# A change to a kernel

A Trainium2 kernel in Tile. Each change is traced through the code before it is run; then its result is given, and at the end why.

## The inputs

From the reference program:

~~~python
D_MODEL = 1024
BATCH = 1
SEQ = 1024
DEPTH = 1
D_MIX = D_MODEL
D_GM = D_MIX // 4
D_RG = D_MIX // 2
D_FT = D_MIX - D_GM - D_RG
GM_HEADS = 4
GM_HEAD_DIM = D_GM // GM_HEADS
GM_CHUNK = 128
RG_HEADS = 8
RG_HEAD_DIM = D_RG // RG_HEADS
RG_CONV = 4
RG_CONV_LEFT = 2
RG_C = 8.0
FT_GROUPS = 4
FT_GROUP_DIM = D_FT // FT_GROUPS
D_FF = 4 * D_MODEL
D_IN = 2 * D_GM + 2 * D_RG + D_FT
SPLITS = (D_GM, 2 * D_GM, 2 * D_GM + D_RG, 2 * D_GM + 2 * D_RG)
EPS = 1e-6
kernel_name = "hybrid_gmlp_rglru_fnet_encoder"
_drawn_inputs = setup_inputs
def setup_inputs(seed: int = 0) -> dict:
    key = jax.random.key(seed)
    ks = jax.random.split(key, 26)
    f32 = jnp.float32
    def nrm(k, shape, scale):
        return jax.random.normal(k, shape, f32) * scale
    def gain(k, shape):
        return 1.0 + 0.05 * jax.random.normal(k, shape, f32)
    u = jax.random.uniform(ks[17], (DEPTH, 2, RG_HEADS, RG_HEAD_DIM), f32, minval=0.9, maxval=0.999)
    a_base = u ** (1.0 / RG_C)
    rg_lam = jnp.log(a_base) - jnp.log1p(-a_base)
    return {
        "x": nrm(ks[0], (BATCH, SEQ, D_MODEL), 1.0),
        "c": nrm(ks[1], (BATCH, D_MODEL), 1.0),
        "w_ada": nrm(ks[2], (DEPTH, D_MODEL, 6 * D_MODEL), 0.5 * D_MODEL ** -0.5),
        "b_ada": nrm(ks[3], (DEPTH, 6 * D_MODEL), 0.01),
        "g_pre_mix": gain(ks[4], (DEPTH, D_MODEL)),
        "g_post_mix": gain(ks[5], (DEPTH, D_MODEL)),
        "w_in": nrm(ks[6], (DEPTH, D_MODEL, D_IN), D_MODEL ** -0.5),
        "gm_ln_g": gain(ks[7], (DEPTH, D_GM)),
        "gm_ln_b": nrm(ks[8], (DEPTH, D_GM), 0.01),
        "gm_w_s": nrm(ks[9], (DEPTH, GM_HEADS, GM_CHUNK, GM_CHUNK), GM_CHUNK ** -0.5),
        "gm_b_s": gain(ks[10], (DEPTH, GM_HEADS, GM_CHUNK)),
        "rg_conv_w": nrm(ks[11], (DEPTH, RG_CONV, D_RG), RG_CONV ** -0.5),
        "rg_conv_b": nrm(ks[12], (DEPTH, D_RG), 0.01),
        "rg_w_a": nrm(ks[13], (DEPTH, 2, RG_HEADS, RG_HEAD_DIM, RG_HEAD_DIM), RG_HEAD_DIM ** -0.5),
        "rg_b_a": nrm(ks[14], (DEPTH, 2, RG_HEADS, RG_HEAD_DIM), 0.01),
        "rg_w_x": nrm(ks[15], (DEPTH, 2, RG_HEADS, RG_HEAD_DIM, RG_HEAD_DIM), RG_HEAD_DIM ** -0.5),
        "rg_b_x": nrm(ks[16], (DEPTH, 2, RG_HEADS, RG_HEAD_DIM), 0.01),
        "rg_lam": rg_lam,
        "ft_w": nrm(ks[18], (DEPTH, FT_GROUPS, FT_GROUP_DIM, FT_GROUP_DIM), FT_GROUP_DIM ** -0.5),
        "ft_b": nrm(ks[19], (DEPTH, FT_GROUPS, FT_GROUP_DIM), 0.01),
        "g_mix_out": gain(ks[20], (DEPTH, D_MIX)),
        "w_out": nrm(ks[21], (DEPTH, D_MIX, D_MODEL), D_MIX ** -0.5),
        "g_pre_ff": gain(ks[22], (DEPTH, D_MODEL)),
        "g_post_ff": gain(ks[23], (DEPTH, D_MODEL)),
        "w_ff1": nrm(ks[24], (DEPTH, D_MODEL, D_FF), D_MODEL ** -0.5),
        "w_ff2": nrm(ks[25], (DEPTH, D_FF, D_MODEL), D_FF ** -0.5),
    }
def setup_inputs(seed=0):
    import zlib
    import numpy as np
    out = dict(_drawn_inputs(seed))
    spreads = {}
    factors = {'b_ada': 3.545,
     'g_pre_mix': 3.517,
     'g_post_mix': 3.531,
     'gm_ln_g': 33.548,
     'gm_ln_b': 64.0,
     'gm_b_s': 33.654,
     'rg_conv_b': 8.0,
     'rg_b_a': 64.0,
     'rg_b_x': 63.607,
     'ft_b': 39.466,
     'g_mix_out': 3.935,
     'g_pre_ff': 3.621,
     'g_post_ff': 3.984}
    for name, (base, spread) in spreads.items():
        noise = np.random.default_rng([zlib.crc32(name.encode()), seed]).standard_normal(out[name].shape)
        drawn = base * np.exp(spread * noise) if base else spread * noise
        out[name] = __import__('jax').numpy.asarray(drawn.astype(out[name].dtype))
    for name, factor in factors.items():
        out[name] = (out[name] * factor).astype(out[name].dtype)
    return out
~~~

## The kernel

This version passes the check below. Parts that the changes do not touch are left out, as marked.

~~~python
from contextlib import nullcontext
import concourse.bass as bass
import concourse.tile as tile
from concourse import mybir
from concourse._compat import with_exitstack
F32 = mybir.dt.float32
F32R = mybir.dt.float32r
AF = mybir.ActivationFunctionType
ALU = mybir.AluOpType
PSUM = bass.MemoryType.PSUM
MUL, ADD, SUB = ALU.mult, ALU.add, ALU.subtract
D = 1024
S = 1024
DFF = 4096
NK = 8
EPS = 1e-6
HALF = ((0, 512), (512, 1024))
PV = {}
_n = 0
for _name, _w in (("b_ada", 48), ("g_pre_mix", 8), ("g_post_mix", 8), ("g_pre_ff", 8), ("g_post_ff", 8),
                  ("g_mix_out", 8), ("conv_w", 16), ("conv_b", 4), ("b_a", 8), ("b_x", 8), ("lam", 8),
                  ("ft_b", 2), ("ln_g", 2), ("ln_b", 2)):
    PV[_name] = (_n, _w)
    _n += _w
NPV = _n
@with_exitstack
def trunk(ctx, tc, xT, c, pv, ident, w_ada, w_k, w_in, w_v, gates, k1, k2, k3, gmft, w_out, w_ff1, w_ff2, out):
    nc = tc.nc
    const = ctx.enter_context(tc.tile_pool(name="const", bufs=1))
    pool = ctx.enter_context(tc.tile_pool(name="pool", bufs=20))
    psum = ctx.enter_context(tc.tile_pool(name="psum", bufs=8, space=PSUM))
    dram = ctx.enter_context(tc.tile_pool(name="dram", bufs=1, space=bass.MemoryType.DRAM))
    V, A, G, T = nc.vector, nc.scalar, nc.gpsimd, nc.tensor
    def tt(name, dt=F32, n=1024):
        return pool.tile([128, n], dt, tag="t", name=name)
    def th(name, dt=F32, n=512):
        return pool.tile([128, n], dt, tag="h", name=name, bufs=7)
    def pb(name="pb"):
        return psum.tile([128, 512], F32, tag="b", name=name)
    def pa(name="pa"):
        return [pb(name), pb(name)]
    def act2(out, ps, func, **kw):
        for h, (a, b) in enumerate(HALF):
            A.activation(out=out[:, a:b], in_=ps[h], func=func, **kw)
    def ctile(name, n, dt=F32, bufs=1):
        return const.tile([128, n], dt, name=name, tag=name, bufs=bufs)
    pvt = ctile("pvt", NPV)
    idt = ctile("idt", 128)
    ones = ctile("ones", 128)
    eps = ctile("eps", 1)
    mod = ctile("mod", 48)
    ab = ctile("ab", 56)
    sp = ctile("sp", 64)
    HL = const.tile([128, 8, 2, 1024], F32R, name="HL", tag="HL")
    big = const.tile([128, 8, 1024], F32, name="big", tag="big")
    x1d = dram.tile([8, 128, 1024], F32, name="x1d", tag="x1d")
    a1, b1, a2, b2, g1, g2, bp1 = (ab[:, i * 8:i * 8 + 8] for i in range(7))
    def col(name, i, n=1):
        a = PV[name][0] + i
        return pvt[:, a:a + n]
    clock = [0.0]
    tasks = []
    busy = [False]
    class Task:
        def __init__(self, gen, delay):
            self.gen, self.at, self.done = gen, clock[0] + delay, False
            tasks.append(self)
        def step(self):
            busy[0] = True
            try:
                self.at = clock[0] + (next(self.gen) or 0.0)
            except StopIteration:
                self.done = True
                tasks.remove(self)
            busy[0] = False
    def spawn(gen, delay=0.0):
        return Task(gen, delay)
    def pump():
        if busy[0]:
            return
        n = 0
        while n < 64:
            due = [t for t in tasks if t.at <= clock[0]]
            if not due:
                return
            min(due, key=lambda t: t.at).step()
            n += 1
    def join(*ts):
        for t in ts:
            while not t.done:
                t.step()
    pe = [None]
    def behind():
        return tc.issue_after(pe[0]) if pe[0] is not None else nullcontext()
    def mm(o, w, x, start, stop, more=False):
        pe[0] = T.matmul(o, w, x, start=start, stop=stop, skip_group_check=more).ins
        n = 1
        for d in o.shape[1:]:
            n *= d
        clock[0] += n / 2400.0 * (4 if w.dtype == F32 else 1)
    def mm3(outs, wh, wl, xs, start, stop, more=False):
        n = len(outs)
        for i in range(n):
            mm(outs[i], wh, xs[i][0], start, False, more)
        for i in range(n):
            mm(outs[i], wh, xs[i][1], False, False, more)
        for i in range(n):
            mm(outs[i], wl, xs[i][0], False, stop, more)
        pump()
    def load(src, n=1024, name="raw", tag="r"):
        r = pool.tile([128, n], F32, tag=tag, name=name, bufs={"r": 4}.get(tag))
        nc.sync.dma_start(out=r, in_=src)
        return r
    def split(src, n=1024, hi=None, lo=None, eng=None):
        hi = tt("hi", F32R, n) if hi is None else hi
        lo = tt("lo", F32R, n) if lo is None else lo
        A.copy(hi, src)
        (eng or V).tensor_tensor(out=lo, in0=src, in1=hi, op=SUB)
        return hi, lo
    wlist = []
    for m in (0, 1, 4, 5):
        wlist.append((("in", m), w_in[m], G))
    for i in range(2):
        wlist.append((("v", i), w_v[i], G))
    for m in (6, 7):
        wlist.append((("in", m), w_in[m], G))
    KO = (6, 7, 0, 1, 2, 3, 4, 5)
    for k in KO:
        wlist.append((("out", k), w_out[k], G))
    for f in range(4):
        wlist.append((("1", f), w_ff1[f], V))
    for b in (0, 1):
        for f in (2 * b, 2 * b + 1):
            wlist.append((("2", f), w_ff2[f], V))
    for f in (30, 31):
        wlist.append((("2", f), w_ff2[f], V))
    windex = {key: i for i, (key, _, _) in enumerate(wlist)}
    wtile, wpos = {}, [0]
    def prep_to(i):
        while wpos[0] <= min(i, len(wlist) - 1):
            key, src, eng = wlist[wpos[0]]
            wtile[key] = split(load(src, tag="r"), eng=eng)
            wpos[0] += 1
    def want(key, ahead=2):
        prep_to(windex[key] + ahead)
        return wtile[key]
    def hx(k, a, b):
        return HL[:, k, 0, a:b], HL[:, k, 1, a:b]
    def rstd(ss, n, dst, w=512):
        c = w // 128
        with behind():
            for i in range(c):
                mm(dst[:, i:i + 1], ss[:, i * 128:(i + 1) * 128], ones[:, 0:1], True, True)
        sd = ctile("sd", 8, bufs=4)
        dg = ctile("dg", 512)
        A.activation(out=sd[:, 0:c], in_=dst[:, 0:c], func=AF.Sqrt, scale=1.0 / n, bias=eps)
        V.reciprocal(sd[:, 4:4 + c], sd[:, 0:c])
        V.tensor_tensor(out=dg[:, 0:w].rearrange("p (i j) -> p i j", i=c),
                        in0=idt.unsqueeze(1).to_broadcast([128, c, 128]),
                        in1=sd[:, 4:4 + c].unsqueeze(2).to_broadcast([128, c, 128]), op=MUL)
        yield 2.6
        with behind():
            mm(dst[:, 0:w], ones, dg[:, 0:w], True, True)
    def run(gen):
        for _ in gen:
            pass
    nc.sync.dma_start(out=pvt, in_=pv)
    cond = tt("cond")
    nc.sync.dma_start(out=cond, in_=c)
    G.memset(ones, 1.0)
    G.memset(eps, EPS)
    def load_x(hh, m):
        a, b = HALF[hh]
        nc.sync.dma_start(out=big[:, m:m + 2, a:b], in_=xT[m:m + 2, :, a:b].rearrange("m p s -> p m s"))
    for m in range(0, 8, 2):
        load_x(0, m)
        if m == 0:
            nc.sync.dma_start(out=idt, in_=ident)
    sg = tt("sg")
    A.activation(out=sg, in_=cond, func=AF.Tanh, scale=0.5)
    V.tensor_scalar(out=sg, in0=sg, scalar1=1.0, scalar2=0.5, op0=ADD, op1=MUL)
    V.tensor_tensor(out=cond, in0=cond, in1=sg, op=MUL)
    def xsum(hh, m, ss, eng):
        a, b = HALF[hh]
        for k in (m, m + 1):
            if k == 0:
                A.activation(out=ss, in_=big[:, k, a:b], func=AF.Square)
                continue
            sq = th("sq")
            A.activation(out=sq, in_=big[:, k, a:b], func=AF.Square)
            eng.tensor_tensor(out=ss, in0=ss, in1=sq, op=ADD)
    wr, ar, wka, wkb = {}, {}, {}, {}
    def stage_load(k):
        wr[k] = load(w_k[k], 768, "wkr", "r")
        ar[k] = (load(w_ada[8 + k], tag="t"), load(w_ada[k], tag="t"))
    def stage_mod(k):
        r1, r0 = ar.pop(k)
        G.tensor_tensor(out=r0, in0=r0, in1=cond, op=MUL)
        V.scalar_tensor_tensor(out=r1, in0=r1, scalar=1.0, in1=cond, op0=MUL, op1=MUL,
                               accum_out=mod[:, 8 + k:9 + k])
        V.scalar_tensor_tensor(out=a1[:, k:k + 1], in0=mod[:, 8 + k:9 + k], scalar=bp1[:, k:k + 1],
                               in1=col("g_pre_mix", k), op0=ADD, op1=MUL)
        raw = wr.pop(k)
        if k % 2 == 0:
            wka[k // 2] = tt("wka", F32R)
        wa, wb = wka[k // 2], tt("wkb", F32R)
        o = (k % 2) * 512
        split(raw[:, 0:256], 256, wa[:, o:o + 256], wa[:, o + 256:o + 512])
        split(raw[:, 256:768], 512, wb[:, 0:512], wb[:, 512:1024])
        wkb[k] = wb
        A.activation(out=r0, in_=r0, func=AF.Copy, accum_out=mod[:, k:k + 1])
        V.tensor_scalar(out=b1[:, k:k + 1], in0=mod[:, k:k + 1], scalar1=col("b_ada", k), scalar2=None, op0=ADD)
    def stage_h(k, hh, rx):
        a, b = HALF[hh]
        xk = big[:, k, a:b]
        V.scalar_tensor_tensor(out=xk, in0=xk, scalar=a1[:, k:k + 1], in1=rx[hh], op0=MUL, op1=MUL)
        A.activation(out=HL[:, k, 0, a:b], in_=xk, func=AF.Identity, bias=b1[:, k:k + 1])
        V.scalar_tensor_tensor(out=HL[:, k, 1, a:b], in0=xk, scalar=b1[:, k:k + 1], in1=HL[:, k, 0, a:b],
                               op0=ADD, op1=SUB)
    def kw(k, m):
        if m < 2:
            o = (k % 2) * 512 + m * 128
            return wka[k // 2][:, o:o + 128], wka[k // 2][:, o + 256:o + 384]
        o = (m - 2) * 128
        return wkb[k][:, o:o + 128], wkb[k][:, o + 512:o + 640]
    def stage_mm(k, hh, ps, ms):
        for m in ms:
            mm3([ps[m]], *kw(k, m), [hx(k, *HALF[hh])], k == 0, k == 7)
    rx = pa("rx")
    ss0 = th("ss")
    for m in range(0, 8, 2):
        xsum(0, m, ss0, V)
    stage_load(0)
    stage_load(1)
    V.tensor_scalar(out=bp1, in0=col("b_ada", 8, 8), scalar1=1.0, scalar2=None, op0=ADD)
    run(rstd(ss0, D, rx[0]))
    stage_mod(0)
    stage_h(0, 0, rx)
    stage_load(2)
    stage_mod(1)
    ss1 = th("ss")
    ps = [pb("zk%d" % i) for i in range(6)]
    def evac_z(m, ps, hh, eng):
        a, b = HALF[hh]
        src = ps[m]
        if eng is A:
            A.copy(big[:, 2 + m, a:b], src)
        else:
            V.tensor_copy(big[:, 2 + m, a:b], src)
    for k in range(8):
        stage_mm(k, 0, ps, range(6))
# ... lines 252 to 261 left out
        if k == 6:
            run(rstd(ss1, D, rx[1]))
    def consts():
        lam = col("lam", 0, 8)
        V.tensor_scalar(out=s0, in0=lam, scalar1=-1.0, scalar2=None, op0=MUL)
        V.tensor_tensor(out=s1, in0=lam, in1=s0, op=ALU.max)
        A.activation(out=s2, in_=s1, func=AF.Exp, scale=-1.0)
        V.tensor_scalar(out=s1, in0=s2, scalar1=2.0, scalar2=None, op0=ADD)
        V.reciprocal(s1, s1)
        V.tensor_tensor(out=s1, in0=s1, in1=s2, op=MUL)
        V.tensor_tensor(out=s2, in0=s1, in1=s1, op=MUL)
        V.tensor_scalar(out=s3, in0=s2, scalar1=2.0 / 19, scalar2=2.0 / 17, op0=MUL, op1=ADD)
        for q in (15, 13, 11, 9, 7, 5, 3, 1):
            V.tensor_tensor(out=s3, in0=s3, in1=s2, op=MUL)
            V.tensor_scalar(out=s3, in0=s3, scalar1=2.0 / q, scalar2=None, op0=ADD)
        V.tensor_tensor(out=s3, in0=s3, in1=s1, op=MUL)
        V.tensor_scalar(out=s0, in0=s0, scalar1=0.0, scalar2=None, op0=ALU.max)
        V.tensor_tensor(out=s3, in0=s3, in1=s0, op=ADD)
        V.tensor_scalar(out=m4, in0=s3, scalar1=-4.0, scalar2=None, op0=MUL)
        V.tensor_scalar(out=p2, in0=s3, scalar1=2.0, scalar2=None, op0=MUL)
        V.tensor_scalar(out=bah, in0=col("b_a", 0, 8), scalar1=0.5, scalar2=None, op0=MUL)
        V.tensor_scalar(out=bxh, in0=col("b_x", 0, 8), scalar1=0.5, scalar2=None, op0=MUL)
# ... lines 284 to 301 left out
    def ada(blk):
        r = load(w_ada[blk], tag="r")
        V.scalar_tensor_tensor(out=r, in0=r, scalar=1.0, in1=cond, op0=MUL, op1=MUL,
                               accum_out=mod[:, blk:blk + 1])
    def vec(dst, blk, gname, one):
        V.tensor_tensor(out=dst, in0=mod[:, blk:blk + 8], in1=col("b_ada", blk, 8), op=ADD)
        if one:
            V.tensor_scalar(out=dst, in0=dst, scalar1=1.0, scalar2=None, op0=ADD)
        if gname:
            V.tensor_tensor(out=dst, in0=dst, in1=col(gname, 0, 8), op=MUL)
    def ada_all():
        for blk in range(16, 48):
            ada(blk)
            yield 2.6
        vec(g1, 16, "g_post_mix", False)
        vec(b2, 24, None, False)
        vec(a2, 32, "g_pre_ff", True)
        vec(g2, 40, "g_post_ff", False)
    def z_mm(m, halves=(0, 1), p=None, ahead=2):
        wh, wl = want(("in", m), ahead)
        p = pa("z") if p is None else p
        for k in range(8):
            cs = slice(k * 128, k * 128 + 128)
            mm3([p[h] for h in halves], wh[:, cs], wl[:, cs],
                [hx(k, *HALF[h]) for h in halves], k == 0, k == 7)
        return p
    xr_t, xs_t = {}, {}
    def conv(t):
        z = big[:, 2 + t, :]
        xr = tt("xr")
        V.tensor_scalar(out=xr, in0=z, scalar1=col("conv_w", 8 + t), scalar2=col("conv_b", t), op0=MUL, op1=ADD)
        for k, (o0, o1, i0, i1) in ((0, (2, 1024, 0, 1022)), (1, (1, 1024, 0, 1023)), (3, (0, 1023, 1, 1024))):
            V.scalar_tensor_tensor(out=xr[:, o0:o1], in0=z[:, i0:i1], scalar=col("conv_w", k * 4 + t),
                                   in1=xr[:, o0:o1], op0=MUL, op1=ADD)
            yield 0.9
        xr_t[t] = xr
        xs_t[t] = split(xr)
    gs_t = {}
    def gate_w(t):
        gr = load(gates[t], 512, "graw")
        gs = tt("gs", F32R)
        split(gr, 512, gs[:, 0:512], gs[:, 512:1024])
        gs_t[t] = gs
    def rg(t):
        gs = gs_t.pop(t)
        xh, xl = xs_t.pop(t)
# ... lines 348 to 387 left out
        G.tensor_tensor(out=st[0][1], in0=st[0][1], in1=st[1][1], op=ADD)
# ... lines 389 to 405 left out
    def ysplit(k, hh):
        a, b = HALF[hh]
        split(big[:, k, a:b], 512, HL[:, k, 0, a:b], HL[:, k, 1, a:b])
# ... lines 409 to 425 left out
    def ft_fold(t):
        z = big[:, 6 + t, :]
        P = tt("pq")
        G.tensor_copy(P[:, 0:513:512], z[:, 0:513:512])
        G.tensor_tensor(out=P[:, 1:512], in0=z[:, 1:512], in1=z[:, 1023:512:-1], op=ADD)
        G.tensor_tensor(out=P[:, 513:1024], in0=z[:, 1:512], in1=z[:, 1023:512:-1], op=SUB)
        q = P[:, 512:1024]
        F = tt("fo")
        G.tensor_tensor(out=F[:, 0:256], in0=P[:, 0:256], in1=P[:, 512:256:-1], op=ADD)
        G.tensor_tensor(out=F[:, 256:512], in0=P[:, 0:256], in1=P[:, 512:256:-1], op=SUB)
        G.memset(F[:, 512:513], 0.0)
        G.tensor_tensor(out=F[:, 513:768], in0=q[:, 1:256], in1=q[:, 511:256:-1], op=SUB)
        G.tensor_tensor(out=F[:, 768:1023], in0=q[:, 1:256], in1=q[:, 511:256:-1], op=ADD)
# ... lines 439 to 443 left out
    def ft_g():
        gt = th("ftg")
        p = pb("gp")
        for t in range(2):
            for i in range(2):
                o = (t * 2 + i) * 128
                mm(p[:, o:o + 128], kt[2][:, 514 + i * 128:642 + i * 128], gm[:, 768 + t * 128:896 + t * 128],
                   True, True)
        A.copy(gt, p)
        return gt
    def ft_a(t, F, ex, gt):
        p = pa("fa")
        for j in range(8):
            o = (t * 2 + j // 4) * 128
            mm(p[j // 4][:, (j % 4) * 128:(j % 4) * 128 + 128], F[:, j * 128:j * 128 + 128], gt[:, o:o + 128], True, True)
            pump()
        q = pb("fx")
        mm(q[:, 0:128], ex, gt[:, t * 256:t * 256 + 128], True, True)
        at, ax = tt("at"), th("ax", F32, 128)
        act2(at, p, AF.Copy)
        A.copy(ax, q[:, 0:128])
        return at, ax
# ... lines 466 to 473 left out
        for dst, pairs in ((Es, ((ba[4], sinE[0]), (ba[5], sinE[1]))),
                           (Ec, ((ba[0], cosE[0]), (ba[1], cosE[1]), (ax, cosE[2]))),
                           (Os, ((ba[6], sinO[0]), (ba[7], sinO[1]))),
                           (Oc, ((ba[2], cosO[0]), (ba[3], cosO[1])))):
# ... lines 478 to 486 left out
        V.scalar_tensor_tensor(out=y[:, 0:513:2], in0=Ec, scalar=b, in1=Es, op0=ADD, op1=SUB)
        V.scalar_tensor_tensor(out=y[:, 514:1024:2], in0=Ec[:, 255:0:-1], scalar=b, in1=Es[:, 255:0:-1], op0=ADD, op1=ADD)
        V.scalar_tensor_tensor(out=y[:, 1:512:2], in0=Oc, scalar=b, in1=Os, op0=ADD, op1=SUB)
        V.scalar_tensor_tensor(out=y[:, 513:1024:2], in0=Oc[:, ::-1], scalar=b, in1=Os[:, ::-1], op0=ADD, op1=ADD)
    def rg_all():
        for t in range(4):
            if t + 1 < 4:
                gate_w(t + 1)
                nxt = conv(t + 1)
            else:
                nxt = iter(())
            for w in rg(t):
                yield w
                next(nxt, None)
            for w in nxt:
                yield w
# ... lines 503 to 519 left out
    F = [ft_fold(t) for t in range(2)]
    for t in range(1):
        act2(big[:, t, :], z_mm(t, ahead=1), AF.Copy)
    FA = [ft_a(t, *F[t], gt) for t in range(2)]
# ... lines 524 to 535 left out
        A.activation(out=big[:, t, :], in_=big[:, t, :], func=AF.Gelu_apprx_tanh)
    for t in range(2):
        A.activation(out=graw[t], in_=graw[t], func=AF.Gelu_apprx_tanh)
        V.tensor_tensor(out=big[:, 2 + t, :], in0=big[:, 2 + t, :], in1=graw[t], op=MUL)
# ... lines 540 to 546 left out
    def vchunk(n):
        return vs[n // 4][:, (n % 4) * 256:(n % 4) * 256 + 256]
    def lnorm():
        for n in range(8):
            V.bn_stats(out=st6[:, n * 6:n * 6 + 6], in_=vchunk(n))
            V.bn_aggr(out=mv[:, n * 2:n * 2 + 2], in_=st6[:, n * 6:n * 6 + 6])
        mv3 = mv.rearrange("p (n k) -> p n k", k=2)
        A.activation(out=rsv[:, 0:8], in_=mv3[:, :, 1], func=AF.Sqrt, bias=eps)
        yield 0.1
        V.reciprocal(rsv[:, 0:8], rsv[:, 0:8])
        V.scalar_tensor_tensor(out=rsv[:, 8:16], in0=mv3[:, :, 0], scalar=-1.0, in1=rsv[:, 0:8], op0=MUL, op1=MUL)
        for n in range(8):
            V.tensor_scalar(out=vchunk(n), in0=vchunk(n), scalar1=rsv[:, n:n + 1], scalar2=rsv[:, 8 + n:9 + n],
                            op0=MUL, op1=ADD)
            yield 0.4
    tln = spawn(lnorm(), 0.0)
    pump()
    tgf = [spawn(norm_group((6, 7), 256), 1.0)]
    def smix():
        tg = th("tg", F32, 256)
        p = pb("rw")
        for h in range(4):
            q = (h % 2) * 64
            mm(p[q:q + 64, (h // 2) * 128:(h // 2) * 128 + 128], ones[:, 0:64], wsT[:, h * 128:h * 128 + 128],
               True, True)
        for t in range(2):
            cs = slice(t * 128, t * 128 + 128)
            V.scalar_tensor_tensor(out=tg[:, cs], in0=p[:, cs], scalar=col("ln_b", t), in1=bsb[:, cs],
                                   op0=MUL, op1=ADD)
        out = []
        for t in range(2):
            p = pa("sp")
            for n in range(8):
                for h in (2 * t, 2 * t + 1):
                    q = (h % 2) * 64
                    mm(p[n // 4][q:q + 64, (n % 4) * 128:(n % 4) * 128 + 128], vchunk(n)[:, h * 64:h * 64 + 64],
                       wsT[:, h * 128:h * 128 + 128], True, True)
                pump()
            s = tt("sg")
            for h, (a, b) in enumerate(HALF):
                V.scalar_tensor_tensor(out=s[:, a:b].rearrange("p (n q) -> p n q", n=4),
                                       in0=p[h].rearrange("p (n q) -> p n q", n=4), scalar=col("ln_g", t),
                                       in1=tg[:, t * 128:t * 128 + 128].unsqueeze(1).to_broadcast([128, 4, 128]),
                                       op0=MUL, op1=ADD)
            out.append(s)
        return out
    def gate(t, p, halves):
        a, b = HALF[halves[0]][0], HALF[halves[-1]][1]
        g = th("gg", F32, b - a)
        for h in halves:
            A.activation(out=g[:, HALF[h][0] - a:HALF[h][1] - a], in_=p[h], func=AF.Gelu_apprx_tanh)
        y = big[:, 2 + t, a:b]
        V.tensor_tensor(out=y, in0=y, in1=g, op=MUL)
    pz = [pa("z"), pa("z")]
    for t in range(2):
        z_mm(6 + t, (0,), pz[t])
        gate(2 + t, pz[t], (0,))
    join(tln)
    sgt = smix()
    for t in range(2):
        V.tensor_tensor(out=big[:, t, :], in0=big[:, t, :], in1=sgt[t], op=MUL)
    tgf.append(spawn(norm_group((0, 1), 256), 2.0))
    def norm_rg(hh):
        a, b = HALF[hh]
        s = th("gss")
        for j, k in enumerate((2, 3, 4, 5)):
            if j == 0:
                A.activation(out=s, in_=big[:, k, a:b], func=AF.Square)
            else:
                q = th("gsq")
                A.activation(out=q, in_=big[:, k, a:b], func=AF.Square)
                V.tensor_tensor(out=s, in0=s, in1=q, op=ADD)
        yield 2.6
        rp = pb("grs")
        yield from rstd(s, 512, rp)
        for k in (2, 3, 4, 5):
            yk = big[:, k, a:b]
            V.scalar_tensor_tensor(out=yk, in0=yk, scalar=col("g_mix_out", k), in1=rp, op0=MUL, op1=MUL)
            ysplit(k, hh)
    tn0 = spawn(norm_rg(0), 0.6)
    for t in range(2):
        z_mm(6 + t, (1,), pz[t])
        gate(2 + t, pz[t], (1,))
    join(*tgf)
    for k in KO[0:4]:
        ysplit(k, 0)
    for k in KO[0:4]:
        ysplit(k, 1)
    tn1 = spawn(norm_rg(1), 0.6)
    osum = {}
    def o_evac(m, hh, p):
        a, b = HALF[hh]
        A.copy(big[:, m, a:b], p)
        if m == 0:
            osum[hh] = th("os")
            A.activation(out=osum[hh], in_=p, func=AF.Square)
        else:
            q = th("oq")
            A.activation(out=q, in_=p, func=AF.Square)
            V.tensor_tensor(out=osum[hh], in0=osum[hh], in1=q, op=ADD)
    def proj(hh, outer, late):
        a, b = HALF[hh]
        n = 4 if outer else 0
        ps = [pb("op%d" % i) for i in range(n)]
        for j, k in enumerate(KO if outer else ()):
            if j == 4:
                join(*late)
            wh, wl = want(("out", k))
            for m in range(n):
                cs = slice(m * 128, m * 128 + 128)
                mm3([ps[m]], wh[:, cs], wl[:, cs], [hx(k, a, b)], j == 0, j == 7)
        for m in range(n):
            o_evac(m, hh, ps[m])
        for m in range(n, 8):
            q = pb("op")
            cs = slice(m * 128, m * 128 + 128)
            for j, k in enumerate(KO):
                wh, wl = wtile["out", k]
                mm3([q], wh[:, cs], wl[:, cs], [hx(k, a, b)], j == 0, j == 7)
            o_evac(m, hh, q)
    def load_half(src, m, hh):
        a, b = HALF[hh]
        xh = pool.tile([128, 512], F32, tag="y", name="xh", bufs=6)
        nc.sync.dma_start(out=xh, in_=src[m][:, a:b])
        return xh
    def resid(hh):
        a, b = HALF[hh]
        r1 = pb("r1")
        yield from rstd(osum[hh], D, r1)
        s = th("xs")
        for m in range(8):
            o = big[:, m, a:b]
            V.scalar_tensor_tensor(out=o, in0=o, scalar=g1[:, m:m + 1], in1=r1, op0=MUL, op1=MUL)
            V.tensor_tensor(out=o, in0=o, in1=load_half(xT, m, hh), op=ADD)
            nc.scalar.dma_start(out=x1d[m][:, a:b], in_=o)
            if m == 0:
                A.activation(out=s, in_=o, func=AF.Square)
            else:
                q = th("xq")
                A.activation(out=q, in_=o, func=AF.Square)
                V.tensor_tensor(out=s, in0=s, in1=q, op=ADD)
            yield 2.1
        yield 2.0
        r2 = pb("r2")
        yield from rstd(s, D, r2)
        for m in range(8):
            o = big[:, m, a:b]
            u = th("u2")
            V.scalar_tensor_tensor(out=u, in0=o, scalar=a2[:, m:m + 1], in1=r2, op0=MUL, op1=MUL)
            A.activation(out=HL[:, m, 0, a:b], in_=u, func=AF.Identity, bias=b2[:, m:m + 1])
            V.scalar_tensor_tensor(out=HL[:, m, 1, a:b], in0=u, scalar=b2[:, m:m + 1], in1=HL[:, m, 0, a:b],
                                   op0=ADD, op1=SUB)
            yield 1.2
    proj(0, True, (tn0,))
    join(tn1, tad)
    tr0 = spawn(resid(0), 0.5)
    proj(1, False, ())
    join(tr0)
    ft = {}
    def ff1(f, halves, ahead=2):
        wh, wl = want(("1", f), ahead)
        p = {h: pb("f1") for h in halves}
        a, b = HALF[halves[0]][0], HALF[halves[-1]][1]
        if len(halves) == 2:
            hi, lo = tt("fh", F32R), tt("fl", F32R)
            for h in halves:
                ft[f, h] = (hi[:, HALF[h][0]:HALF[h][1]], lo[:, HALF[h][0]:HALF[h][1]])
            ft[f] = (hi, lo)
        else:
            hl = tt("fhl", F32R)
            hi, lo = ft[f, halves[0]] = hl[:, 0:512], hl[:, 512:1024]
        for k in range(8):
            cs = slice(k * 128, k * 128 + 128)
            mm3([p[h] for h in halves], wh[:, cs], wl[:, cs],
                [hx(k, *HALF[h]) for h in halves], k == 0, k == 7)
        r = tt("fr", F32, b - a)
        for h in halves:
            A.activation(out=r[:, HALF[h][0] - a:HALF[h][1] - a], in_=p[h], func=AF.Relu)
        A.activation(out=hi, in_=r, func=AF.Square)
        V.tensor_tensor(out=r, in0=r, in1=r, op=MUL)
        V.tensor_tensor(out=lo, in0=r, in1=hi, op=SUB)
    def ff2(b, halves, first, ahead=2):
        fs = (2 * b, 2 * b + 1)
        ws = [want(("2", f), ahead) for f in fs]
        for m in range(8):
            p = {h: pb("f2") for h in halves}
            cs = slice(m * 128, m * 128 + 128)
            for j, f in enumerate(fs):
                mm3([p[h] for h in halves], ws[j][0][:, cs], ws[j][1][:, cs],
                    [ft[f, h] for h in halves], j == 0, j == 1)
            for h in halves:
                acc = big[:, m, HALF[h][0]:HALF[h][1]]
                if first:
                    V.tensor_copy(acc, p[h])
                else:
                    V.tensor_tensor(out=acc, in0=acc, in1=p[h], op=ADD)
    order = [None]
    def hlsplit(raw, eng, name):
        t = tt(name, F32R)
        with tc.issue_after(order[0]) if order[0] is not None else nullcontext():
            order[0] = A.copy(t[:, 0:512], raw).ins
        eng.tensor_tensor(out=t[:, 512:1024], in0=raw, in1=t[:, 0:512], op=SUB)
        return t[:, 0:512], t[:, 512:1024]
    def comb(x, y, op, eng, name):
        t = th(name)
        eng.tensor_tensor(out=t, in0=x, in1=y, op=op)
        return t
    hT = {}
    def h_comb(p):
        def raw(k, h):
            t = th("hr")
            a, b = HALF[h]
            G.tensor_tensor(out=t, in0=HL[:, k, 0, a:b], in1=HL[:, k, 1, a:b], op=ADD)
            return t
        b11, b12 = raw(p, 0), raw(p, 1)
        T1 = comb(b12, b11, SUB, V, "hT")
# ... lines 763 to 769 left out
        hT["M6", p] = hlsplit(T2, V, "hc")
        dst = HL[:, p, 0, 512:1024], HL[:, p, 1, 512:1024]
        A.copy(dst[0], T4)
        V.tensor_tensor(out=dst[1], in0=T4, in1=dst[0], op=SUB)
        hT["M4", p] = dst
        hT["M1", p] = hx(p, 0, 512)
        hT["M2", p] = hx(4 + p, 0, 512)
        hT["M3", p] = hx(4 + p, 512, 1024)
    O1 = ("M1", "M2", "M6", "M5", "M7", "M4", "M3")
    O2 = ("M2", "M1", "M4", "M5", "M7", "M3", "M6")
    class FF1:
        def __init__(self, b):
            self.b, self.S, self.W = b, {}, {}
        def load(self):
            b = self.b
            wa, wb = (load(w_ff1[f]) for f in (2 * b, 2 * b + 1))
            self.a = wa[:, 0:512], wa[:, 512:1024], wb[:, 0:512], wb[:, 512:1024]
        def prep(self, i):
            a11, a12, a21, a22 = self.a
            S, q = self.S, O1[i]
            if q == "M6":
                S[1] = comb(a21, a22, ADD, G, "S1")
                S[2] = comb(S[1], a11, SUB, G, "S2")
            raw = {"M1": lambda: a11, "M2": lambda: a12, "M4": lambda: a22, "M5": lambda: S[1],
                   "M6": lambda: S[2], "M7": lambda: comb(a11, a21, SUB, G, "S3"),
                   "M3": lambda: comb(a12, S[2], SUB, V, "S4")}[q]()
            self.W[q] = hlsplit(raw, G, "wc")
        def step(self, i):
            q = O1[i]
            if i == 0:
                self.y = [pool.tile([128, 512], F32, tag="y", name="y", bufs=6) for _ in range(4)]
            c11, c12, c21, c22 = self.y
            first = q != "M2"
            if first:
                self.p = pb("f1")
                if q == "M5":
                    self.p5 = self.p
            p = self.p
            wh, wl = self.W.pop(q)
            for k in range(4):
                cs = slice(k * 128, k * 128 + 128)
                mm3([p], wh[:, cs], wl[:, cs], [hT[q, k]], first and k == 0, k == 3, not first)
            if q == "M1":
                A.copy(c21, p)
            elif q == "M2":
                A.activation(out=c11, in_=p, func=AF.Relu)
                A.activation(out=c11, in_=c11, func=AF.Square)
            elif q == "M6":
                V.tensor_tensor(out=c21, in0=c21, in1=p, op=ADD)
            elif q == "M5":
                V.tensor_tensor(out=c12, in0=c21, in1=p, op=ADD)
            elif q == "M7":
                V.tensor_tensor(out=c21, in0=c21, in1=p, op=ADD)
                V.tensor_tensor(out=c22, in0=c21, in1=self.p5, op=ADD)
            elif q == "M4":
                V.tensor_tensor(out=c21, in0=c21, in1=p, op=SUB)
                self.act(c21)
            else:
                V.tensor_tensor(out=c12, in0=c12, in1=p, op=ADD)
                self.act(c12)
                self.act(c22)
                ya_t[self.b] = self.y
        def act(self, c):
            A.activation(out=c, in_=c, func=AF.Relu)
            A.activation(out=c, in_=c, func=AF.Square)
    class FF2:
        def __init__(self, b):
            self.b, self.S, self.W, self.X = b, {}, {}, {}
        def load(self):
            b = self.b
            ra, rb = (load(w_ff2[f]) for f in (2 * b, 2 * b + 1))
            self.a = ra[:, 0:512], rb[:, 0:512], ra[:, 512:1024], rb[:, 512:1024]
        def prep(self, i):
            a11, a12, a21, a22 = self.a
            S, q = self.S, O2[i]
            if q == "M5":
                S[1] = comb(a21, a22, ADD, G, "S1")
            if q == "M3":
                S[2] = comb(S[1], a11, SUB, G, "S2")
            raw = {"M1": lambda: a11, "M2": lambda: a12, "M4": lambda: a22, "M5": lambda: S[1],
                   "M6": lambda: S[2], "M7": lambda: comb(a11, a21, SUB, G, "S3"),
                   "M3": lambda: comb(S[2], a12, SUB, V, "S4")}[q]()
            self.W[q] = hlsplit(raw, G, "wc")
        def xprep(self, i):
            b11, b12, b21, b22 = ya_t[self.b]
            S, q = self.S, O2[i]
            if q == "M4":
                S["T1"] = comb(b12, b11, SUB, V, "T1")
                S["T2"] = comb(b22, S["T1"], SUB, V, "T2")
            raw = {"M1": lambda: b11, "M2": lambda: b21, "M3": lambda: b22, "M5": lambda: S["T1"],
                   "M6": lambda: S["T2"], "M4": lambda: comb(S["T2"], b21, SUB, V, "T4"),
                   "M7": lambda: comb(b22, b12, SUB, V, "T3")}[q]()
            self.X[q] = hlsplit(raw, V, "xc")
        def step(self, i):
            q = O2[i]
            first = q not in ("M1", "M5", "M3")
            if first:
                self.p = [pb("f2") for _ in range(4)]
            ps = self.p
            wh, wl = self.W.pop(q)
            x = self.X.pop(q)
            for m in range(4):
                cs = slice(m * 128, m * 128 + 128)
                mm3([ps[m]], wh[:, cs], wl[:, cs], [x], first, True, not first)
            for m in range(4):
                acc, op = {"M2": (big[:, 4 + m, 0:512], SUB), "M1": (big[:, m, 0:512], ADD),
                           "M4": (big[:, 4 + m, 0:512], SUB), "M5": (big[:, 4 + m, 512:1024], ADD),
                           "M7": (big[:, 4 + m, 0:512], ADD), "M3": (big[:, m, 512:1024], ADD),
                           "M6": (big[:, 4 + m, 0:512], ADD)}[q]
                V.tensor_tensor(out=acc, in0=acc, in1=ps[m], op=op)
    ya_t = {}
    def last(b, lo, hi):
        fs = (2 * b, 2 * b + 1)
        ws = [want(("2", f)) for f in fs]
        n = hi - lo
        sm = th("fs", F32, n)
        for m in range(8):
            p = pb("f3")[:, 0:n]
            cs = slice(m * 128, m * 128 + 128)
            for j, f in enumerate(fs):
                mm3([p], ws[j][0][:, cs], ws[j][1][:, cs], [(ft[f][0][:, lo:hi], ft[f][1][:, lo:hi])], j == 0, j == 1)
            acc = big[:, m, lo:hi]
            V.tensor_tensor(out=acc, in0=acc, in1=p, op=ADD)
            if m == 0:
                A.activation(out=sm, in_=acc, func=AF.Square)
            else:
                q = th("fq", F32, n)
                A.activation(out=q, in_=acc, func=AF.Square)
                V.tensor_tensor(out=sm, in0=sm, in1=q, op=ADD)
        return sm
    def finish(sm, lo, hi):
        n = hi - lo
        xin = []
        for m in range(0, 8, 2):
            xh = tt("xh", F32, 2 * n).rearrange("p (m s) -> p m s", m=2)
            nc.sync.dma_start(out=xh, in_=x1d[m:m + 2, :, lo:hi].rearrange("m p s -> p m s"))
            xin.append(xh)
        r = pb("r3")
        yield from rstd(sm, D, r, n)
        for m in range(8):
            o = big[:, m, lo:hi]
            V.scalar_tensor_tensor(out=o, in0=o, scalar=g2[:, m:m + 1], in1=r[:, 0:n], op0=MUL, op1=MUL)
            (G if m % 3 == 1 else V).tensor_tensor(out=o, in0=o, in1=xin[m // 2][:, m % 2, :], op=ADD)
            if m % 2 == 1:
                nc.sync.dma_start(out=out[m - 1:m + 1, :, lo:hi].rearrange("m p s -> p m s"),
                                  in_=big[:, m - 1:m + 1, lo:hi])
            yield 0.9
    tr1 = spawn(resid(1), 0.5)
    for f in range(4):
        ff1(f, (0,), min(2, 3 - f))
    ff2(0, (0,), True, 1)
    ff2(1, (0,), False, 0)
    join(tr1)
    def h_all():
        for p in range(4):
            h_comb(p)
            yield 4.0
    B0 = 2
    b1s = {b: FF1(b) for b in range(B0, 16)}
    b2s = {b: FF2(b) for b in range(B0, 15)}
    b1s[B0].load()
    for f in range(4):
        ff1(f, (1,))
    th_ = spawn(h_all(), 0.0)
    ff2(0, (1,), True)
    ff2(1, (1,), False)
    join(th_)
    for m in range(4):
        V.tensor_tensor(out=big[:, m, 512:1024], in0=big[:, 4 + m, 512:1024], in1=big[:, m, 512:1024], op=SUB)
        V.tensor_tensor(out=big[:, 4 + m, 512:1024], in0=big[:, 4 + m, 512:1024], in1=big[:, 4 + m, 0:512], op=SUB)
        V.tensor_tensor(out=big[:, 4 + m, 0:512], in0=big[:, 4 + m, 0:512], in1=big[:, m, 0:512], op=SUB)
    OFF, LEAD, XLEAD, LOAD = 3.0, 4.0, 3.0, 8.0
    ev = []
    for b in range(B0, 16):
        t0 = 14.0 * (b - B0)
        if b > B0:
            ev.append((t0 - LOAD, b1s[b].load, ()))
        for i in range(7):
            ev.append((t0 + 2 * i - LEAD, b1s[b].prep, (i,)))
            ev.append((t0 + 2 * i, b1s[b].step, (i,)))
        if b < 15:
            t0 += 14.0 + OFF
            ev.append((t0 - LOAD, b2s[b].load, ()))
            for i in range(7):
                ev.append((t0 + 2 * i - LEAD, b2s[b].prep, (i,)))
                ev.append((t0 + 2 * i - XLEAD, b2s[b].xprep, (i,)))
                ev.append((t0 + 2 * i, b2s[b].step, (i,)))
    for _, fn, args in sorted(ev, key=lambda e: e[0]):
        fn(*args)
    for j, f in enumerate((30, 31)):
        hi, lo = tt("fh", F32R), tt("fl", F32R)
        for h, (a, b) in enumerate(HALF):
            split(ya_t[15][2 * j + h], 512, hi[:, a:b], lo[:, a:b])
        ft[f] = (hi, lo)
    for m in range(4):
        V.tensor_tensor(out=big[:, 4 + m, 0:512], in0=big[:, 4 + m, 0:512], in1=big[:, m, 0:512], op=ADD)
    for m in range(4):
        G.tensor_tensor(out=big[:, 4 + m, 512:1024], in0=big[:, 4 + m, 512:1024], in1=big[:, 4 + m, 0:512], op=ADD)
        G.tensor_tensor(out=big[:, m, 512:1024], in0=big[:, 4 + m, 512:1024], in1=big[:, m, 512:1024], op=SUB)
    tf = None
    for lo, hi in ((0, 512), (512, 768), (768, 1024)):
        sm = last(15, lo, hi)
        if tf is not None:
            join(tf)
        tf = spawn(finish(sm, lo, hi), 0.6)
    join(tf)
def _layout(inp):
    import numpy as np
    f = lambda n: np.asarray(inp[n])
    cols = lambda v: v.reshape(-1, 128).T
    dt = f("x").dtype
    pv = np.concatenate([
        cols(f("b_ada")[0]), cols(f("g_pre_mix")[0]), cols(f("g_post_mix")[0]), cols(f("g_pre_ff")[0]),
        cols(f("g_post_ff")[0]), cols(f("g_mix_out")[0]), cols(f("rg_conv_w")[0].reshape(-1)),
        cols(f("rg_conv_b")[0]), cols(f("rg_b_a")[0].reshape(-1)), cols(f("rg_b_x")[0].reshape(-1)),
        cols(f("rg_lam")[0].reshape(-1)), cols(f("ft_b")[0].reshape(-1)), cols(f("gm_ln_g")[0]),
        cols(f("gm_ln_b")[0])], axis=1)
    w_in = f("w_in")[0]
    wi = w_in.reshape(8, 128, 14, 128).transpose(2, 1, 0, 3).reshape(14, 128, 1024)[:8]
    wv = w_in[:, 256:512].reshape(2, 4, 128, 256).transpose(0, 2, 1, 3).reshape(2, 128, 1024)
    gates = np.zeros((4, 128, 2, 2, 128), dt)
    for j, n in enumerate(("rg_w_a", "rg_w_x")):
        w = f(n)[0].reshape(2, 4, 2, 64, 64)
        for e in range(2):
            gates[:, e * 64:e * 64 + 64, :, j, e * 64:e * 64 + 64] = w[:, :, e].transpose(1, 2, 0, 3)
    gates = gates.reshape(4, 128, 512)
    ftw = np.zeros((128, 2, 128), dt)
    w = f("ft_w")[0].reshape(2, 2, 64, 64)
    for e in range(2):
        ftw[e * 64:e * 64 + 64, :, e * 64:e * 64 + 64] = w[:, e].transpose(1, 0, 2)
    bs = np.repeat(f("gm_b_s")[0].reshape(2, 2, 1, 128), 64, axis=2).reshape(2, 128, 128).transpose(1, 0, 2)
    gmft = np.concatenate([f("gm_w_s")[0].transpose(2, 0, 1).reshape(128, 512), bs.reshape(128, 256),
                           ftw.reshape(128, 256)], axis=1)
    tw = 2 * np.pi / S
    t = np.arange(128)[:, None]
    p = np.arange(257)[None, :]
    o = 2 * np.arange(256)[None, :] + 1
    c2 = np.zeros((128, 257))
    c2[0] = 1.0 - 2.0 * (np.arange(257) % 2)
    k1 = np.concatenate([np.cos(tw * (2 * p * t % S)), np.cos(tw * (2 * p * (t + 128) % S)), c2], axis=1)
    u = np.arange(64)
    ang = 2 * np.pi * (u[:, None] * u[None, :] % 64) / 64
    ch = np.zeros((128, 2, 128))
    for e in range(2):
        ch[e * 64:e * 64 + 64, 0, e * 64:e * 64 + 64] = np.cos(ang) / 256
        ch[e * 64:e * 64 + 64, 1, e * 64:e * 64 + 64] = np.sin(ang) / 256
    k2 = np.concatenate([np.sin(tw * (2 * p * t % S)), np.sin(tw * (2 * p * (t + 128) % S)), ch.reshape(128, 256)], axis=1)
    k3 = np.concatenate([np.cos(tw * (o * t % S)), np.cos(tw * (o * (t + 128) % S)),
                         np.sin(tw * (o * (t + 1) % S)), np.sin(tw * (o * (t + 129) % S))], axis=1)
    f32 = np.float32
    return {
        "xT": f("x")[0].T.reshape(8, 128, 1024),
        "c": np.broadcast_to(f("c")[0], (128, 1024)),
        "pv": pv,
        "ident": np.eye(128, dtype=f32),
        "w_ada": f("w_ada")[0].T.reshape(48, 128, 1024),
        "w_k": w_in[:, 1024:].reshape(8, 128, 768),
        "w_in": wi,
        "w_v": wv,
        "gates": gates,
        "k1": k1.astype(f32), "k2": k2.astype(f32), "k3": k3.astype(f32),
        "gmft": gmft,
        "w_out": f("w_out")[0].reshape(8, 128, 1024),
        "w_ff1": f("w_ff1")[0].reshape(8, 128, 32, 128).transpose(2, 1, 0, 3).reshape(32, 128, 1024),
        "w_ff2": f("w_ff2")[0].reshape(32, 128, 1024),
    }
def kernel(**inputs):
# ... lines 1037 to 1041 left out
    for name, a in _layout(inputs).items():
        a = np.ascontiguousarray(a)
        arrays[f"in_{name}_dram"] = a
        args.append(nc.dram_tensor(f"in_{name}_dram", a.shape, mybir.dt.from_np(a.dtype), kind="ExternalInput").ap())
    args.append(nc.dram_tensor("out_0_dram", (8, 128, 1024), F32, kind="ExternalOutput").ap())
    with tile.TileContext(nc) as tc:
        trunk(tc, *args)
    r = run_bass_kernel_spmd(nc, [arrays], core_ids=[0])
    o = r.results[0]["out_0_dram"].reshape(1024, 1024)
    return np.ascontiguousarray(o.T)[None]
~~~

## The check

Each version is built for the chip and then run in the instruction-level simulator with its race detector on. The run must end, and the outputs must be finite and agree with the reference within bounds. A version can fail by a data race, a semaphore race, a deadlock, NaN or inf, wrong values, a read of memory that it has not written, or a refusal by the build. The simulator fills memory that was never written with NaN and refuses most reads of bytes that still belong to an earlier tile. Tile gives a tile its slot at its first write; tiles of one tag take their slots in the order in which the code first writes them, while other ready work may be reordered; a deadlock over slots is found when the kernel is built.

## Change 1, to the kernel above

~~~diff
--- before.py
+++ after.py
@@ -34,7 +34,7 @@
     def tt(name, dt=F32, n=1024):
         return pool.tile([128, n], dt, tag="t", name=name)
     def th(name, dt=F32, n=512):
-        return pool.tile([128, n], dt, tag="h", name=name, bufs=7)
+        return pool.tile([128, n], dt, tag="h", name=name, bufs=8)
     def pb(name="pb"):
         return psum.tile([128, 512], F32, tag="b", name=name)
     def pa(name="pa"):
@@ -107,9 +107,10 @@
         for i in range(n):
             mm(outs[i], wl, xs[i][0], False, stop, more)
         pump()
+    ld = [None]
     def load(src, n=1024, name="raw", tag="r"):
         r = pool.tile([128, n], F32, tag=tag, name=name, bufs={"r": 4}.get(tag))
-        nc.sync.dma_start(out=r, in_=src)
+        ld[0] = nc.sync.dma_start(out=r, in_=src).ins
         return r
     def split(src, n=1024, hi=None, lo=None, eng=None):
         hi = tt("hi", F32R, n) if hi is None else hi
@@ -148,9 +149,11 @@
         return HL[:, k, 0, a:b], HL[:, k, 1, a:b]
     def rstd(ss, n, dst, w=512):
         c = w // 128
+        ss = ss if isinstance(ss, list) else [ss]
         with behind():
             for i in range(c):
-                mm(dst[:, i:i + 1], ss[:, i * 128:(i + 1) * 128], ones[:, 0:1], True, True)
+                for j, t in enumerate(ss):
+                    mm(dst[:, i:i + 1], t[:, i * 128:(i + 1) * 128], ones[:, 0:1], j == 0, j == len(ss) - 1)
         sd = ctile("sd", 8, bufs=4)
         dg = ctile("dg", 512)
         A.activation(out=sd[:, 0:c], in_=dst[:, 0:c], func=AF.Sqrt, scale=1.0 / n, bias=eps)
@@ -666,7 +669,7 @@
             o_evac(m, hh, q)
     def load_half(src, m, hh):
         a, b = HALF[hh]
-        xh = pool.tile([128, 512], F32, tag="y", name="xh", bufs=6)
+        xh = pool.tile([128, 512], F32, tag="y", name="xh", bufs=5)
         nc.sync.dma_start(out=xh, in_=src[m][:, a:b])
         return xh
     def resid(hh):
@@ -797,7 +800,7 @@
         def step(self, i):
             q = O1[i]
             if i == 0:
-                self.y = [pool.tile([128, 512], F32, tag="y", name="y", bufs=6) for _ in range(4)]
+                self.y = [pool.tile([128, 512], F32, tag="y", name="y", bufs=5) for _ in range(4)]
             c11, c12, c21, c22 = self.y
             first = q != "M2"
             if first:
@@ -882,7 +885,7 @@
         fs = (2 * b, 2 * b + 1)
         ws = [want(("2", f)) for f in fs]
         n = hi - lo
-        sm = th("fs", F32, n)
+        sm = [th("fs", F32, n) for _ in range(2)]
         for m in range(8):
             p = pb("f3")[:, 0:n]
             cs = slice(m * 128, m * 128 + 128)
@@ -890,30 +893,74 @@
                 mm3([p], ws[j][0][:, cs], ws[j][1][:, cs], [(ft[f][0][:, lo:hi], ft[f][1][:, lo:hi])], j == 0, j == 1)
             acc = big[:, m, lo:hi]
             V.tensor_tensor(out=acc, in0=acc, in1=p, op=ADD)
-            if m == 0:
-                A.activation(out=sm, in_=acc, func=AF.Square)
+            if m < 2:
+                A.activation(out=sm[m], in_=acc, func=AF.Square)
             else:
                 q = th("fq", F32, n)
                 A.activation(out=q, in_=acc, func=AF.Square)
-                V.tensor_tensor(out=sm, in0=sm, in1=q, op=ADD)
+                (G if m % 2 else V).tensor_tensor(out=sm[m % 2], in0=sm[m % 2], in1=q, op=ADD)
         return sm
+    def load_x1(lo, hi):
+        n = hi - lo
+        g = 1024 // n
+        xin = []
+        for m in range(0, 8, g):
+            xh = tt("xh", F32, g * n).rearrange("p (m s) -> p m s", m=g)
+            with tc.issue_after(ld[0]):
+                nc.sync.dma_start(out=xh, in_=x1d[m:m + g, :, lo:hi].rearrange("m p s -> p m s"))
+            xin += [xh[:, i, :] for i in range(g)]
+        return xin
     def finish(sm, lo, hi):
         n = hi - lo
-        xin = []
-        for m in range(0, 8, 2):
-            xh = tt("xh", F32, 2 * n).rearrange("p (m s) -> p m s", m=2)
-            nc.sync.dma_start(out=xh, in_=x1d[m:m + 2, :, lo:hi].rearrange("m p s -> p m s"))
-            xin.append(xh)
+        xin = load_x1(lo, hi)
         r = pb("r3")
         yield from rstd(sm, D, r, n)
         for m in range(8):
             o = big[:, m, lo:hi]
             V.scalar_tensor_tensor(out=o, in0=o, scalar=g2[:, m:m + 1], in1=r[:, 0:n], op0=MUL, op1=MUL)
-            (G if m % 3 == 1 else V).tensor_tensor(out=o, in0=o, in1=xin[m // 2][:, m % 2, :], op=ADD)
+            G.tensor_tensor(out=o, in0=o, in1=xin[m], op=ADD)
             if m % 2 == 1:
                 nc.sync.dma_start(out=out[m - 1:m + 1, :, lo:hi].rearrange("m p s -> p m s"),
                                   in_=big[:, m - 1:m + 1, lo:hi])
             yield 0.9
+    def last128(b, lo, hi):
+        fs = (2 * b, 2 * b + 1)
+        ws = [want(("2", f)) for f in fs]
+        xh = tt("xh").rearrange("p (m s) -> p m s", m=8)
+        with tc.issue_after(ld[0]):
+            nc.sync.dma_start(out=xh, in_=x1d[:, :, lo:hi].rearrange("m p s -> p m s"))
+        r = pb("r4")
+        sq, og = [], []
+        for g in range(2):
+            p = pb("f4")
+            for i in range(4):
+                cs = slice((g * 4 + i) * 128, (g * 4 + i) * 128 + 128)
+                for j, f in enumerate(fs):
+                    mm3([p[:, i * 128:i * 128 + 128]], ws[j][0][:, cs], ws[j][1][:, cs],
+                        [(ft[f][0][:, lo:hi], ft[f][1][:, lo:hi])], j == 0, j == 1)
+            acc = big[:, 4 * g:4 * g + 4, lo:hi]
+            V.tensor_tensor(out=acc, in0=acc, in1=p.rearrange("p (m s) -> p m s", m=4), op=ADD)
+            q = th("fq")
+            A.activation(out=q.rearrange("p (m s) -> p m s", m=4), in_=acc, func=AF.Square)
+            sq += [q[:, i * 128:i * 128 + 128] for i in range(4)]
+        for m in range(8):
+            A.activation(out=big[:, m, lo:hi], in_=big[:, m, lo:hi], func=AF.Copy, scale=g2[:, m:m + 1])
+        with behind():
+            for i, q in enumerate(sq):
+                mm(r[:, 0:1], q, ones[:, 0:1], i == 0, i == 7)
+        sd = ctile("sd", 8, bufs=4)
+        dg = ctile("dg", 512)
+        A.activation(out=sd[:, 0:1], in_=r[:, 0:1], func=AF.Sqrt, scale=1.0 / D, bias=eps)
+        V.reciprocal(sd[:, 4:5], sd[:, 0:1])
+        V.tensor_scalar(out=dg[:, 0:128], in0=idt, scalar1=sd[:, 4:5], scalar2=None, op0=MUL)
+        yield 0.5
+        with behind():
+            mm(r[:, 0:128], ones, dg[:, 0:128], True, True)
+        for g in range(2):
+            acc = big[:, 4 * g:4 * g + 4, lo:hi]
+            V.tensor_tensor(out=acc, in0=acc, in1=r[:, 0:128].unsqueeze(1).to_broadcast([128, 4, 128]), op=MUL)
+            V.tensor_tensor(out=acc, in0=acc, in1=xh[:, 4 * g:4 * g + 4, :], op=ADD)
+            nc.sync.dma_start(out=out[4 * g:4 * g + 4, :, lo:hi].rearrange("m p s -> p m s"), in_=acc)
     tr1 = spawn(resid(1), 0.5)
     for f in range(4):
         ff1(f, (0,), min(2, 3 - f))
@@ -966,13 +1013,12 @@
     for m in range(4):
         G.tensor_tensor(out=big[:, 4 + m, 512:1024], in0=big[:, 4 + m, 512:1024], in1=big[:, 4 + m, 0:512], op=ADD)
         G.tensor_tensor(out=big[:, m, 512:1024], in0=big[:, 4 + m, 512:1024], in1=big[:, m, 512:1024], op=SUB)
-    tf = None
-    for lo, hi in ((0, 512), (512, 768), (768, 1024)):
-        sm = last(15, lo, hi)
-        if tf is not None:
-            join(tf)
-        tf = spawn(finish(sm, lo, hi), 0.6)
-    join(tf)
+    sm = last(15, 0, 512)
+    tf = spawn(finish(sm, 0, 512), 3.0)
+    sm = last(15, 512, 896)
+    tg = spawn(finish(sm, 512, 896), 2.4)
+    run(last128(15, 896, 1024))
+    join(tf, tg)
 def _layout(inp):
     import numpy as np
     f = lambda n: np.asarray(inp[n])
~~~

### Trace

**Step 1. The hunks in order.**
- `th`: tag "h" goes from 7 to 8 slots of 2 KiB per partition.
- `load`: keeps the instruction of the newest load DMA in `ld[0]`.
- `rstd`: `ss` may be a list, and the sums accumulate over its members in columns of `dst`.
- `load_half`, `FF1.step`: tag "y" goes from 6 to 5 slots of 2 KiB.
- `last`: two partial sums `sm[0]`, `sm[1]`; odd additions go to G.
- `load_x1`: new; tag "t" tiles, DMA from `x1d` under `issue_after(ld[0])`.
- `finish`: uses `load_x1`, and all residual additions are on G.
- `last128`: new; banks "f4" and "r4", tags "t", "h", "sd", "dg".
- The tail: column ranges 0:512, 512:896 and 896:1024, with tasks `tf` and `tg`, then `run(last128(...))`, then `join(tf, tg)`.

**Step 2. Space.** "h" grows by 2048 bytes per partition and "y" shrinks by 2048. "sd" and "dg" are existing tags with the same shapes. The total does not move.

**Step 3. Can tag "y" with 5 slots stall for ever?** Take FF1 block b at time t0. Its first writes are c21 at t0, c11 at t0+2, c12 at t0+6, c22 at t0+8. FF2(b) `xprep` i runs at t0+14+2i. Block b+1 writes c21' at t0+14 (fifth slot) and c11' at t0+16. At that point b11 and b21 still have readers in `xprep(2)` at t0+18, so the write of c11' waits for work later in the code.

Does that work depend on c11'? `comb(b12, b11, SUB, V, "T1")` reads finished tiles of block b and takes an "h" slot. The chain through `order[0]` holds only `hlsplit` copies, not the Relu into c11'. The M1 bank waits meanwhile: 1, plus 4 for f2, plus 1 for M6, is 6 of 8. T1 can go ahead, b11 is released, and c11' proceeds. c12' then takes b21's slot after T4, and c22' takes b12's after `xprep(4)`, which sorts before `step(4)` at t0+22. This is a stall, not a cycle. In the last block, b = 15 waits on FF2(14) in the same way and nothing follows it.

**Step 4. `rstd` with a list.** For w = 384, c = 3. Column i gets j = 0 with start and j = 1 with stop, one after the other. The Trainium skill's PSUM page says `first_mm` clears bits, not data, so a finished column keeps its sum when the next column starts. `dg[:, 0:384]` splits into 3 by 128. Sums and shapes hold.

**Step 5. `last` and `load_x1`.** At m = 0 and 1 the Squares write `sm[0]` and `sm[1]` before any addition reads them; m = 2 adds to `sm[0]` on V, m = 3 to `sm[1]` on G, m = 7 to `sm[1]` on G. G touches SBUF only. For n = 384, g = 1024//384 = 2, giving four tiles of 768 elements. Tag "t" at the tail holds 4 weight tiles, 4 fh/fl, 4 + 4 xh and 1 for `last128`: 17 of 20. `ld[0]` is a load issued long before, so those edges point backwards.

**Step 6. `last128` operands.** `p` gets eight finished 128-column accumulations over two banks, four per bank, each closed before the next opens. V adds one PSUM input to one SBUF input. The final multiply takes `r[:, 0:128]` as its only PSUM operand. Nothing illegal here.

**Step 7. Who holds "dg" when `last128` writes it?** The tag has one slot: `ctile("dg", 512)` has `bufs=1`. Both `rstd` and `last128` ask for a new tile of it. `rstd` writes `dg`, then has `yield 2.6`, and only when resumed reads it in `mm(dst[:, 0:w], ones, dg[:, 0:w], True, True)`. So what is the state of `tg` at that moment?

Let C be the clock when `last(15, 512, 896)` returns. `tg` is due at C+2.4. In `last128` each `mm3` has three F32R matmuls of 128 columns: 3 × 128/2400 = 0.16. There are 2 × 4 × 2 = 16 of them.
- First: the clock is C+0.16, and `tg` is not due.
- Middle, eighth: C+1.28, not due.
- Fifteenth: C+2.40, due or short by rounding.
- Sixteenth: C+2.56, certainly due.

`pump()` ends each `mm3`, and `busy[0]` is false because `run` is not a Task. So `tg` takes its first step no later than the sixteenth: `load_x1`, six one-column matmuls, and the write of its tile, called dgT here. It then asks for 2.6 more.

At most one `mm3` (0.16) remains, so `tg` is not due again. The rest of `last128` calls `mm`, which never pumps, and `run` ignores `yield 0.5`.

**Step 8. Did `tf` also hold it?** `tf` starts 3.0 into the second `last`, which lasts 8 × 0.96 = 7.68. Its second half comes near 5.6, so its `dg` matmul is already emitted. Only dgT is open.

**Step 9. Following the open tile.** The emitted order is:
1. V writes dgT (`tg`).
2. `V.tensor_scalar(out=dg[:, 0:128], in0=idt, ...)` first-writes `last128`'s tile, dgL. It needs the one slot, so dgT must be released.
3. `mm(r[:, 0:128], ones, dg[:, 0:128], True, True)` reads dgL and becomes `pe[0]`.
4. `join(tf, tg)` finishes `tf`, which has no matmul left, then resumes `tg`: `with behind(): mm(dst[:, 0:w], ones, dg[:, 0:w], ...)` reads dgT. `behind()` is `tc.issue_after(pe[0])`, so this matmul is ordered after item 3.

Could reordering help? dgT is released only after item 4's matmul. That is placed behind item 3, item 3 needs dgL, and dgL needs dgT's slot. Swapping the two first writes would break the cycle, but one tag's tiles are first written in code order, dgT first. The cycle is closed by edges alone, whatever the timing on the engines.

**Step 10. Why did earlier overlaps of `rstd` tasks not do this?** Two Tasks each wait 2.6 between write and read, so under `pump` the earlier writer also reads first. In the version before, `join(tf)` ran before the next `spawn`. `run(last128(...))` lets a later writer read first, with `join(tf, tg)` only afterwards.

**Step 11. Remaining place.** "sd" has 4 slots, so `tg` and `last128` hold different ones. "h" holds two `sm` of `tg` and two `fq`, within 8.

**Step 12. Forecast.** The "y" inversion resolves by reordering. The "dg" cycle is certain from the printed delays, since 2.56 exceeds 2.4 and 2.6 outlasts the remainder. A cycle over slots is found at the build, before any value is computed, so the version should fail as a deadlock.

Verdict before the run: it deadlocks (chance of passing: 7 in 100).

### Result

The version deadlocked.

~~~text
DeadlockException: Deadlock detected!
Tile dg_8258 (needed by I-8261, InstTensorScalarPtr from kernel.py::955) is waiting for a slot of tag 'dg' (without tag= or offset=, a tile's tag is its name) of pool 'const' (bufs=1); all of that tag's slots are held by dg_8234.
If the tiles on a line above must be live at the same time, raise bufs= for their tag or give some of them another tag.
  line 1093, in kernel: with tile.TileContext(nc) as tc:
~~~

## Trying a fix

Steps 7 to 9 found this. dg_8234 is dgT, written in `rstd` for `tg` and still unread. dg_8258 is dgL, which I-8261, `V.tensor_scalar` in `last128`, first-writes. `last128` can take its diagonal from another tag; "h" needs no added space.

~~~diff
--- before.py
+++ after.py
@@ -950,5 +950,5 @@
                 mm(r[:, 0:1], q, ones[:, 0:1], i == 0, i == 7)
         sd = ctile("sd", 8, bufs=4)
-        dg = ctile("dg", 512)
+        dg = th("dgl", F32, 128)
         A.activation(out=sd[:, 0:1], in_=r[:, 0:1], func=AF.Sqrt, scale=1.0 / D, bias=eps)
         V.reciprocal(sd[:, 4:5], sd[:, 0:1])
~~~

The first write of dgL no longer waits for dgT. In "h", two `sm` of `tg`, two `fq` and the diagonal make 5 of 8, and earlier users have their last readers already emitted. Space stays equal. "t" holds at most 17 of 20, and the long-lived PSUM tiles are five. The risk left is a fault hidden by the deadlock, such as the per-column scale on `AF.Copy` or the 5-slot "y". A pass is likely. Chance of passing: 86 in 100.

The patched version passed the check.

The run confirms that moving the diagonal of `last128` off the one-slot tag lets the version build and pass; the patched version was not run on a chip. The patch cures the fault for the check. It adds no order and keeps the change whole, at the price of one of the 8 "h" slots while the diagonal is live. No hunk was tested alone, so none is proven. No printed line shows another place to mend.

## Why change 1 failed

A tile that waits for a slot must not stand in front of the last reader of the tile that holds the slot, where data or an edge makes that reader wait, directly or through others, for the waiting tile's first write and no other slot of the tag can come free. The rule comes from the message together with the `behind()` edge. Before the change `join(tf)` ran before each new `spawn`, so only one `finish` was open, and no `run` of a second user of the tag stood beside it.

On a chip. The build stops while the instructions are being ordered, so no program exists and nothing reaches a chip.

The trace in hindsight. Step 7 decided the verdict by counting 2.56 against 2.4 and 2.6, and step 9 closed the cycle through `behind()`.

Step 8 has a false number: "Its second half comes near 5.6". `tf` is stepped at the first `pump()` past 3.0, which ends the seventh `mm3` at 3.36. Its 2.6 then runs to about 5.97, and the next `pump()` is that of the thirteenth, at about 6.25. That is still inside the second `last`, so only the `tg` tile was open, as the step concluded. The step's 7.68 also leaves out that matmul of `tf`, which has 512 columns and an F32 weight and adds 0.85, so the second `last` lasts about 8.55.

The patched version keeps the five slots of tag "y" and builds, so the doubt of step 3 is settled for the build. Steps 7 to 9, which carry the verdict, rest on printed lines. Step 10 does not quite: the body of `norm_group` is left out, and its argument covers `pump()` only, while `join` steps a task without regard to the clock.

To carry over. When a change lets a second user of a one-slot tag go on, by `run` or `join` or from the main code, while a spawned task holds a tile of that tag across a `yield`, count the clock to see whether the newer tile is first written before the older one's reader is emitted. Then check whether any edge, here that of `issue_after`, makes that reader wait, directly or through others, for the newer tile's first write.
